# A change to a kernel

A Trainium2 kernel in raw Bass. Each change is traced through the code before it is run; then its result is given, and at the end why.

## The inputs

From the reference program:

~~~python
D_MODEL = 1024
BATCH = 1
SEQ = 256
DEPTH = 2
N_MIXERS = 4
N_CONV = (DEPTH + 3) // N_MIXERS
N_SGU = (DEPTH + 2) // N_MIXERS
N_GDN = (DEPTH + 1) // N_MIXERS
N_MLA = DEPTH // N_MIXERS
N_DENSE = (DEPTH + 1) // 2
N_MOE = DEPTH // 2
DEEPNORM_ALPHA = (2 * DEPTH) ** 0.25
DEEPNORM_BETA = (8 * DEPTH) ** -0.25
CONV_WIDTH = 31
SGU_CHUNK = 128
SGU_GROUPS = 8
SGU_HALF = 2 * D_MODEL
GDN_HEADS = 8
GDN_DK = 128
GDN_DV = 128
GDN_CONV = 4
GDN_CHUNK = 64
GDN_QKV = 2 * GDN_HEADS * GDN_DK + GDN_HEADS * GDN_DV
GDN_PROJ = GDN_QKV + GDN_HEADS * GDN_DV + 2 * GDN_HEADS
MLA_HEADS = 8
MLA_Q_RANK = 512
MLA_KV_RANK = 256
MLA_NOPE = 128
MLA_ROPE = 64
MLA_V = 128
ROPE_THETA = 10000.0
Q_BLOCK = 128
FFN_HIDDEN = 7 * D_MODEL // 2
N_EXPERTS = 8
TOP_K = 2
MOE_BLOCK = 256
kernel_name = "hybrid_conv_sgu_gdn_mla_moe_deepnorm_adaln"
~~~

The reference program's inputs, by name, type and shape:

~~~text
x: float32 [1, 256, 1024]
c: float32 [1, 1024]
positions: int32 [1, 256]
ada_w: float32 [2, 1024, 6144]
ada_b: float32 [2, 6144]
ln_g: float32 [2, 2, 1024]
ln_b: float32 [2, 2, 1024]
conv_w_in: float32 [1, 1024, 2048]
conv_dw: float32 [1, 31, 1024]
conv_dw_b: float32 [1, 1024]
conv_ln_g: float32 [1, 1024]
conv_ln_b: float32 [1, 1024]
conv_w_out: float32 [1, 1024, 1024]
sgu_w_in: float32 [1, 1024, 4096]
sgu_b_in: float32 [1, 4096]
sgu_ln_g: float32 [1, 2048]
sgu_ln_b: float32 [1, 2048]
sgu_w_s: float32 [1, 8, 128, 128]
sgu_b_s: float32 [1, 8, 128]
sgu_w_out: float32 [1, 2048, 1024]
gdn_w_in: float32 [0, 1024, 4112]
gdn_conv: float32 [0, 4, 3072]
gdn_a_log: float32 [0, 8]
gdn_dt_bias: float32 [0, 8]
gdn_norm_g: float32 [0, 128]
gdn_w_out: float32 [0, 1024, 1024]
mla_w_in: float32 [0, 1024, 832]
mla_q_norm_g: float32 [0, 512]
mla_kv_norm_g: float32 [0, 256]
mla_w_uq: float32 [0, 512, 1536]
mla_w_ukv: float32 [0, 256, 2048]
mla_w_out: float32 [0, 1024, 1024]
ffn_w_in: float32 [1, 1024, 7168]
ffn_w_out: float32 [1, 3584, 1024]
moe_router: float32 [1, 1024, 8]
moe_w_in: float32 [1, 8, 1024, 7168]
moe_w_out: float32 [1, 8, 3584, 1024]
~~~

## The kernel

This version passes the check below. Parts that the changes do not touch are left out, as marked.

~~~python
from contextlib import ExitStack
import concourse.bass as bass
from concourse import mybir
ALU = mybir.AluOpType
ACT = mybir.ActivationFunctionType
F32 = mybir.dt.float32
F32R = mybir.dt.float32r
I32 = mybir.dt.int32
U32 = mybir.dt.uint32
P = 128
BANK = 512
SLOTS = 7
UNIT = 2048
HALF = UNIT // 2
def hybrid_trunk(nc, x, c, ada_w, ada_b, ln_g, ln_b, conv_w_in, conv_dw, conv_dw_b, conv_ln_g,
                 conv_ln_b, conv_w_out, sgu_w_in, sgu_b_in, sgu_ln_g, sgu_ln_b, sgu_w_s, sgu_b_s,
                 sgu_w_out, ffn_w_in, ffn_w_out, moe_router, moe_w_in, moe_w_out, out):
    _, S, D = x.shape
    NT = S // P
    KC = D // P
    F = ffn_w_out.shape[1]
    NJ = F // BANK
    FC = F // P
    E = moe_router.shape[2]
    TAPS = conv_dw.shape[1]
    PADL = TAPS - 1
    HS = sgu_w_out.shape[1]
    HC = HS // P
    G = sgu_w_s.shape[1]
    GW = HS // G
    DEPTH = ada_w.shape[0]
    ALPHA = (2 * DEPTH) ** 0.25
    SEG = 6
    ADB = SEG * D // BANK
    XS = 32
    CAP = P + XS
    NCOL = E + 4
# ... lines 38 to 45 stand in the diff
        return w.rearrange("(k p) n -> p k n", p=P)[:, 4 * kh:4 * kh + 4, col:col + BANK]
    def out_unit(w, m):
        return w.rearrange("(k p) n -> p k n", p=P)[:, 2 * m:2 * m + 2, :]
    units, ada_at, split_at = [], [], []
    def add_ada(layer, b):
        for kh in range(2):
            ada_at.append(len(units))
            units.append(("ada", len(ada_at) - 1, in_unit(ada_w[layer], b * BANK, kh)))
    def add_split(ap):
        split_at.append(len(units))
        units.append(("split", len(split_at) - 1, ap))
    for b in range(4):
        add_ada(0, b)
    for blk in range(2):
        for col in (D, 0):
            for kh in range(2):
# ... lines 62 to 85 left out
    with ExitStack() as ctx:
        def sem(name):
            return ctx.enter_context(nc.semaphore(name))
# ... lines 89 to 98 left out
        ident = sb("ident", [P, P])
# ... lines 100 to 103 left out
        vcols = sb("vcols", [P, P])
# ... lines 105 to 110 left out
        wsT = sb("wsT", [P, G, P])
        bsT = sb("bsT", [P, G])
# ... lines 113 to 118 left out
        ps = ctx.enter_context(nc.psum_tensor("ps", [P, 8, BANK], F32))
        ARENA = 80
        sb("arena", [P, ARENA * 256])
        base = nc.sbuf_base - ARENA * 1024
        def at(kib, name, shape, dt=F32):
            return nc.alloc_sbuf_tensor_at(name, shape, dt, offset=int(base + kib * 1024))
        hT_hi = at(0, "hT_hi", [P, KC, S], F32R)
        hT_lo = at(8, "hT_lo", [P, KC, S], F32R)
        ztmp_early = at(8, "ztmp_early", [P, NT, D])
        ztmp_late = at(24, "ztmp_late", [P, NT, D])
        h32 = at(16, "h32", [P, KC, S])
        ypad = at(24, "ypad", [P, KC, PADL + S])
        ycv = at(34, "ycv", [P, KC, S])
        ysq = at(42, "ysq", [P, KC, S])
        y_hi = at(50, "y_hi", [P, KC, S], F32R)
        y_lo = at(58, "y_lo", [P, KC, S], F32R)
        sig = at(66, "sig", [P, 4, S])
# ... lines 136 to 141 stand in the diff
        dwrow = at(43, "dwrow", [TAPS, D])
        bsrow = at(47, "bsrow", [G, P])
        wsr = at(50, "wsr", [P, G, P])
        wsm = at(54, "wsm", [P, G, P])
        f_sil = at(16, "f_sil", [P, NT, BANK])
        f_hid = at(20, "f_hid", [P, NT, BANK])
        hid_hi = at(24, "hid_hi", [P, FC, S], F32R)
        hid_lo = at(52, "hid_lo", [P, FC, S], F32R)
        vv = at(24, "vv", [P, NT, HS])
        uu = at(40, "uu", [P, NT, HS])
        s_lng = at(56, "s_lng", [P, HS])
        s_lnb = at(64, "s_lnb", [P, HS])
        brow = at(72, "brow", [P, 2, BANK])
        uT_hi = at(0, "uT_hi", [P, HC, S], F32R)
        uT_lo = at(56, "uT_lo", [P, HC, S], F32R)
# ... lines 157 to 175 left out
        def small(name, cols, dt=F32):
            t = nc.alloc_sbuf_tensor_at(name, [P, *cols], dt, offset=base + small_at[0])
# ... lines 178 to 197 left out
        before = small("before", [E])
# ... lines 199 to 203 left out
        meta = small("meta", [XF + 1 + NCOL])
        metai = small("metai", [XF + 1 + NCOL], I32)
        landed = [sem(f"landed{i}") for i in range(SLOTS)]
        x_landed, vec_landed, misc_landed = sem("x_landed"), sem("vec_landed"), sem("misc_landed")
        rows_landed, gb_landed = sem("rows_landed"), sem("gb_landed")
        sln_landed = sem("sln_landed")
        brow_landed = [sem("brow_landed0"), sem("brow_landed1")]
        stored = sem("stored")
        lo_seen = sem("lo_seen")
        consts, pool_step, ws_masked = sem("consts"), sem("pool_step"), sem("ws_masked")
        hi_ready, lo_ready, half_used = sem("hi_ready"), sem("lo_ready"), sem("half_used")
        ada_used, ada_copied, ada_sums, ada_out = sem("ada_used"), sem("ada_copied"), sem("ada_sums"), sem("ada_out")
        vec_ps, vec_out, ws_ps, ws_out = sem("vec_ps"), sem("vec_out"), sem("ws_ps"), sem("ws_out")
        csil_ready, modb_ready, iota_ready = sem("csil_ready"), sem("modb_ready"), sem("iota_ready")
        pad_zero = sem("pad_zero")
# ... lines 219 to 224 stand in the diff
        y_done, ab_ready, rows_used = sem("y_done"), sem("ab_ready"), sem("rows_used")
        silu_out, hid_out, hidT_ps, hidT_hi, hidT_lo = (
            sem(n) for n in ("silu_out", "hid_out", "hidT_ps", "hidT_hi", "hidT_lo"))
        zb_out, gelu_out, vvar, vdev, v_normed, v_scaled, v_ready, sv_ps, gated, uT_ps, uT_hi_out, \
            uT_lo_out = (
            sem(n) for n in ("zb_out", "gelu_out", "vvar", "vdev", "v_normed", "v_scaled", "v_ready", "sv_ps", "gated", "uT_ps",
                             "uT_hi_out", "uT_lo_out"))
        logit_ps, mdif, mgate, mask_ready, rank_ps, meta_ready = (
            sem(n) for n in ("logit_ps", "mdif", "mgate", "mask_ready", "rank_ps", "meta_ready"))
        oneh_out, pick_ready, picked_ps, xe32_out, xe_hi_out, xe_ready = (
            sem(n) for n in ("oneh_out", "pick_ready", "picked_ps", "xe32_out", "xe_hi_out",
                             "xe_ready"))
        ggT_ps, ggT_out, ye_ready, spread_ps, acc_out = (
            sem(n) for n in ("ggT_ps", "ggT_out", "ye_ready", "spread_ps", "acc_out"))
        dve_step, dve_turn, dve_last = sem("dve_step"), sem("dve_turn"), sem("dve_last")
# ... lines 240 to 251 left out
        def _(sp):
# ... lines 253 to 257 left out
            for pos, (kind, n, src) in enumerate(units):
# ... lines 259 to 264 left out
                dst = ring[:, pos % SLOTS, :].rearrange("p (k n) -> p k n", k=src.shape[1])
                sp.dma_start(dst, src).then_inc(landed[pos % SLOTS], 16)
# ... lines 267 to 270 left out
            def expert(e, i, wholly):
                for u in range(FFU):
                    h = 2 * (MOE + u - SLOTS) + 2
                    if wholly is None:
                        sp.wait_ge(half_used, i * (2 * FFU) + h)
                    else:
                        sp.wait_ge(lo_ready, i * (2 * FFU) + h)
                        sp.sem_inc(lo_seen, 1)
                        sp.wait_ge(half_used, (i * (2 * FFU) + wholly[u >= SLOTS]) + (h - 4))
# ... lines 280 to 286 left out
                    dst = ring[:, u % SLOTS, :].rearrange("p (k n) -> p k n", k=k)
                    sp.dma_start(dst, src).then_inc(landed[u % SLOTS], 16)
# ... lines 289 to 298 left out
                    e = sp.value_load(metai[0:1, bass.ds(i - E, 1)], min_val=0, max_val=E - 1)
                    expert(e, i, freed(i))
                sp.nop()
            for t in range(NT):
                sp.wait_ge(x_ready, 2 * 3 + t + 1)
                sp.dma_start(out[0, tok(t), :], xs[:, t, :]).then_inc(stored, 16)
            sp.wait_ge(stored, 16 * NT)
        @block.gpsimd
        def _(pool):
            pool.memset(ident[:, :], 0.0).then_inc(pool_step, 1)
            pool.memset(ones[:, :], 1.0).then_inc(pool_step, 1)
            pool.memset(tri[:, :], 0.0).then_inc(pool_step, 1)
            pool.memset(sel4[:, :], 0.0).then_inc(pool_step, 1)
            pool.iota(iota_i[:, :], pattern=[[1, CAP]], base=0, channel_multiplier=0).then_inc(pool_step, 1)
            pool.wait_ge(pool_step, 5)
            pool.affine_select(out=ident[:, :], in_=ident[:, :], compare_op=ALU.not_equal, fill=1.0, base=0,
# ... lines 315 to 334 stand in the diff
                for t in range(NT):
                    pool.tensor_tensor(dst[:, t, :], xs[:, t, :], lng[:, :], ALU.mult).then_inc(pool_step, 1)
                pool.wait_ge(pool_step, 5 + NT * (q + 1))
                for t in range(NT):
                    pool.tensor_tensor(dst[:, t, :], dst[:, t, :], lnb[:, :], ALU.add).then_inc(rows_used, 1)
            def norm_rows(q):
                pool.wait_ge(rows_used, NT * q)
                pool.dma_start(lng[:, :], ln_g[q // 2, q % 2].partition_broadcast(P)).then_inc(rows_landed, 16)
                pool.dma_start(lnb[:, :], ln_b[q // 2, q % 2].partition_broadcast(P)).then_inc(rows_landed, 16)
            affine(0, xs)
            norm_rows(1)
            pool.dma_start(g1row[:, :], ada_b[1, 2 * D:3 * D].partition_broadcast(P)).then_inc(gb_landed, 16)
            pool.wait_ge(x_ready, 4)
            pool.dma_start(s_lng[:, :], sgu_ln_g[0].partition_broadcast(P)).then_inc(sln_landed, 16)
            pool.dma_start(s_lnb[:, :], sgu_ln_b[0].partition_broadcast(P)).then_inc(sln_landed, 16)
            for q in range(8):
# ... lines 351 to 358 left out
                if q in (5, 6):
# ... lines 360 to 362 left out
                    pool.tensor_tensor(vv[:, t, :], vv[:, t, :], s_lng[:, :], ALU.mult).then_inc(v_scaled, 1)
                    pool.wait_ge(v_scaled, t + 1)
                    pool.tensor_tensor(vv[:, t, :], vv[:, t, :], s_lnb[:, :], ALU.add).then_inc(v_ready, 1)
            affine(2, acc)
            norm_rows(3)
            def gate_slots(item, n):
                pool.wait_ge(oneh_out, n)
                pool.tensor_tensor(ggate[:, :, :], oneh[:, :, 0:P], gcol[:, :, item].broadcast_to([P, NT, P]), ALU.mult)
                for t in range(NT):
                    op = pool.tensor_tensor(ggx[:, t, :].rearrange("p (g n) -> p g n", g=4),
                                            oneh[:, t:t + 1, P:CAP].broadcast_to([P, 4, XS]),
                                            gcol[:, t:t + 1, item].broadcast_to([P, 4, XS]), ALU.mult)
# ... lines 375 to 384 left out
        def _(pe):
# ... lines 386 to 410 left out
            def turn_x(q, t):
                if q:
                    pe.wait_ge(x_ready, 2 * (q - 1) + t + 1)
                for k in range(KC):
                    mm = nc.tensor.transpose(ps[:, XB[t] + k // 4, (k % 4) * P:(k % 4 + 1) * P],
                                             xs[:, t, tok(k)], ident[:, :])
                mm.then_inc(xT_ps, 1)
            def out_unit_rows(h, hb, a_hi, a_lo, kc, nt, first, last, extra=None):
                pe.wait_ge(lo_ready, h + 1)
                for t in range(nt):
                    for dh in range(2):
                        mm = three(ps[:, YB[t] + dh, :], a_hi[:, kc, tok(t)], a_lo[:, kc, tok(t)],
                                   w_hi[:, hb, dh * BANK:(dh + 1) * BANK], w_lo[:, hb, dh * BANK:(dh + 1) * BANK],
                                   first, last)
                if extra is not None:
                    mm = extra_out(extra, hb % 2, kc)
                mm.then_inc(half_used, 1)
# ... lines 428 to 434 left out
            def in_unit_rows(h, hb, a_hi, a_lo, k0, nt, bank, extra=None):
# ... lines 436 to 440 left out
                mm.then_inc(half_used, 1)
            def first_block(h0, q):
                for t in range(NT):
                    pe.wait_ge(h_ready, 2 * q + t + 1)
                    for s in range(4):
# ... lines 446 to 450 left out
                        if t:
                            mm.then_inc(half_used, 1)
            def last_rows(h0, a_hi, a_lo, n):
                for t in range(NT):
                    for s in range(4):
# ... lines 456 to 464 left out
                        if t:
                            mm.then_inc(half_used, 1)
# ... lines 467 to 481 left out
            def swiglu(h0, c0, nt, a_hi, a_lo, hid, e_hi, e_lo, after, extra=False):
                for u in range(FFU):
# ... lines 484 to 487 left out
                    elif nt == NT and u >= FFU - 2:
                        if u == FFU - 2:
                            last_rows(h0 + (2 * FFU - 4), e_hi, e_lo, FC)
                    elif u < INU:
# ... lines 492 to 505 left out
                    if u % 4 == 1 and 5 <= u <= INU + 1:
# ... lines 507 to 509 left out
                        for t in range(nt):
                            for f in range(4):
                                mm = nc.tensor.transpose(ps[:, 4 + t, f * P:(f + 1) * P], hid[:, t, tok(f)],
                                                         ident[:, :])
                        if nt == 1:
                            mm = nc.tensor.transpose(ps[:, 5, 0:P], hidx[:, :], ident[:, :])
# ... lines 516 to 519 left out
            nc.tensor.transpose(ps[:, 6, 0:P], vecs[:, :], ident[:, :])
            nc.tensor.transpose(ps[:, 6, P:P + 48], vecs2[:, :], ident[0:48, 0:48]).then_inc(vec_ps, 1)
            pe.wait_ge(misc_landed, 64)
            for k in range(KC):
                nc.tensor.transpose(ps[:, 5, TAPS * k:TAPS * (k + 1)], dwrow[:, tok(k)], ident[0:TAPS, 0:TAPS])
            nc.tensor.transpose(ps[:, 5, 256:256 + G], bsrow[:, :], ident[0:G, 0:G]).then_inc(vec_ps, 1)
            pe.wait_ge(csil_ready, 1)
            pe.wait_ge(vec_out, 3)
# ... lines 528 to 531 left out
            for n in range(4):
# ... lines 533 to 537 left out
                if n == 0:
                    pe.wait_ge(ws_masked, 1)
                    for g in range(G):
                        mm = nc.tensor.transpose(ps[:, g // 4, (g % 4) * P:(g % 4 + 1) * P], wsm[:, g, :], ident[:, :])
                    mm.then_inc(ws_ps, 1)
            pe.wait_ge(h_ready, 2)
            pe.wait_ge(ws_out, 1)
            pe.wait_ge(ada_out, 4)
            for i in range(8):
                blk, part, kh = i // 4, (i % 4) // 2, i % 2
                if blk and kh == 0:
                    pe.wait_ge(glu_out if part else sig_out, 1)
                for s in range(2):
                    h = 2 * i + s
                    pe.wait_ge(lo_ready, h + 1)
                    for ch in range(4):
                        for kk in range(2):
                            k = 4 * kh + 2 * s + kk
                            w = slice(kk * BANK + ch * P, kk * BANK + (ch + 1) * P)
                            mm = three(ps[:, 4 * part + ch, 0:S], w_hi[:, h % 4, w], w_lo[:, h % 4, w],
                                       hT_hi[:, k, :], hT_lo[:, k, :], k == 0, k == KC - 1)
                    mm.then_inc(half_used, 1)
# ... lines 560 to 578 stand in the diff
                if ch % 4 == 0:
                    pe.wait_ge(squared, ch // 4 + 1)
                mm = nc.tensor.matmul(ps[:, 5, 0:S], ones[:, :], ysq[:, ch, :], start=(ch == 0), stop=(ch == KC - 1))
            mm.then_inc(var_ps, 1)
            pe.wait_ge(ada_out, ADB)
            pe.wait_ge(y_ready, 1)
            for kc in range(KC - 4):
                h = 2 * CONV_OUT + kc
                out_unit_rows(h, h % 4, y_hi, y_lo, kc, NT, kc == 0, False)
            pe.wait_ge(y_ready, 2)
            last_rows(2 * FFN - 4, y_hi, y_lo, KC)
            turn_x(1, 0)
            def ada_between(u):
                if u < INU and u % 2 and u // 2 < ADB:
                    ada_rows(ADB + u // 2, 6)
# ... lines 594 to 609 left out
            for t in range(NT):
# ... lines 611 to 613 left out
                for g in range(G):
# ... lines 615 to 617 left out
            for r in range(2 * NT * 2):
# ... lines 619 to 622 left out
                for f in range(4):
                    mm = nc.tensor.transpose(ps[:, XB[t] + m % 2, f * P:(f + 1) * P],
                                             uu[:, t, tok(4 * m + f)], ident[:, :])
# ... lines 626 to 661 left out
                        if extra:
                            mm = nc.tensor.matmul(ps[:, SB[t][dh], :], ggT[:, NT + t, :], yex[:, cols],
                                                  start=False, stop=True)
                mm.then_inc(spread_ps, 1)
            def spread_last(flag):
                with pe.If(flag > 0):
                    spread(True)
                with pe.Else():
                    spread(False)
                pe.nop()
            pe.wait_ge(pick_ready, 1)
            pick()
            pe.wait_ge(meta_ready, 1)
            items = pe.value_load(metai[0:1, 4:5], min_val=E, max_val=NCOL - 1)
            with pe.Fori(0, items) as i:
# ... lines 677 to 683 stand in the diff
                        pe.wait_ge(acc_out, i + 1)
                        for t in range(NT):
                            nc.tensor.transpose(ps[:, 6, tok(t)], ggate[:, t, :], ident[:, :])
                        for t in range(NT):
                            mm = nc.tensor.transpose(ps[:, 6, tok(NT + t)], ggx[:, t, :], ident[:, :])
                        mm.then_inc(ggT_ps, 1)
                    if u == INU + 3:
                        pe.wait_ge(pick_ready, i + 2)
                        pick()
                    if u == INU - 1:
                        pe.wait_ge(ggT_out, i + 1)
                pe.wait_ge(xe_ready, i * 2 + 2)
                h0, c0 = i * (2 * FFU) + 2 * MOE, i * NJ + NJ
                with pe.If(is_extra > 0):
                    pe.wait_ge(ye_ready, i + 1)
# ... lines 699 to 702 left out
            pe.wait_ge(ye_ready, items + 1)
            spread_last(pe.value_load(metai[0:1, bass.ds(items + XF, 1)], min_val=0, max_val=1))
        @block.scalar
        def _(act):
# ... lines 707 to 711 left out
            def split_unit(n):
                pos = split_at[n]
                for s in range(2):
                    h = 2 * n + s
                    if h >= 4:
                        act.wait_ge(half_used, h - 3)
# ... lines 718 to 723 left out
            def modulate(q, gain, shift, tiles=(0, 1)):
                for t in tiles:
# ... lines 726 to 728 left out
                    elif t == 0:
                        act.wait_ge(ab_ready, q)
                    for k in range(KC):
                        op = nc.scalar.activation(h32[:, k, tok(t)], ps[:, XB[t] + k // 4, (k % 4) * P:(k % 4 + 1) * P],
                                                  ACT.Identity, bias=shift[:, k:k + 1], scale=gain[:, k:k + 1])
# ... lines 734 to 744 left out
            def swiglu(h0, c0, nt, unit, sil, e_hi, after):
                for u in range(FFU):
                    unit(u)
                    if u % 4 == 3 and u < INU:
                        j = (u - 3) // 4
                        act.wait_ge(half_used, h0 + 2 * (4 * j + 2))
# ... lines 751 to 763 left out
                                                      ps[:, 4 + t, :].rearrange("p (k n) -> p k n", k=4), ACT.Copy)
                        op.then_inc(hidT_hi, 1)
                    after(u)
            act.dma_start(dwrow[:, :], conv_dw[0]).then_inc(misc_landed, 16)
            act.dma_start(bsrow[:, :], sgu_b_s[0]).then_inc(misc_landed, 16)
            act.dma_start(wsr[:, :, :], sgu_w_s[0].rearrange("g t s -> t g s")).then_inc(misc_landed, 16)
            act.dma_start(router[:, :, :], moe_router[0].rearrange("(k p) e -> p k e", p=P)).then_inc(misc_landed, 16)
            act.wait_ge(vec_out, 1)
            nc.scalar.activation(csil[:, :, :], vcols[:, 96:104].unsqueeze(2).broadcast_to([P, KC, 32]), ACT.Silu)\
                .then_inc(csil_ready, 1)
            for n in range(4):
                ada_copy(n, 6)
                if n == 1:
                    act.wait_ge(ws_ps, 1)
                    nc.scalar.activation(wsT[:, :, :], ps[:, 0:2, :].rearrange("p b (g n) -> p (b g) n", g=4), ACT.Copy)\
                        .then_inc(ws_out, 1)
# ... lines 780 to 785 stand in the diff
                    blk = i // 4
                    act.wait_ge(half_used, 8 * blk + 4)
# ... lines 788 to 803 stand in the diff
                    .then_inc(squared, 1)
            act.wait_ge(cvar, 1)
            nc.scalar.activation(cst[:, 2, :], cst[:, 1, :], ACT.Sqrt).then_inc(cdev, 1)
            for i in range(2):
                split_unit(CONV_OUT + i)
            for hf in range(2):
                act.wait_ge(normed, hf + 1)
                for ch in range(4 * hf, 4 * hf + 4):
                    op = nc.scalar.activation(ysq[:, ch, :], ycv[:, ch, :], ACT.Silu,
                                              bias=vcols[:, 120 + ch:121 + ch], scale=vcols[:, 112 + ch:113 + ch])
                op.then_inc(cact, 1)
            for i in range(2, 4):
                split_unit(CONV_OUT + i)
            next_stage(0, FFN)
            def ffn_unit(u):
                if u >= 2:
# ... lines 820 to 829 left out
                                     z[:, :, (q % 4) * BANK:(q % 4 + 1) * BANK], ACT.Gelu).then_inc(gelu_out, 1)
            for i in range(2, 18):
                split_unit(SGU + i)
                if i % 2:
                    gelu((i - 3) // 2)
                if i in (10, 12):
                    t = (i - 10) // 2
                    act.wait_ge(vvar, t + 1)
                    nc.scalar.activation(dev[:, t:t + 1], var[:, t:t + 1], ACT.Sqrt).then_inc(vdev, 1)
            for r in range(8):
                t, m = r % 2, r // 2
                act.wait_ge(uT_ps, r + 1)
                nc.scalar.activation(uT_hi[:, 4 * m:4 * m + 4, tok(t)],
                                     ps[:, XB[t] + m % 2, :].rearrange("p (k n) -> p k n", k=4), ACT.Copy)\
                    .then_inc(uT_hi_out, 1)
            for m in range(2, HC // 2):
                split_unit(SGU_OUT + m)
            def moe_unit(i):
                def unit(u):
                    for s in range(2):
                        act.wait_ge(half_used, i * (2 * FFU) + (2 * (MOE + u) + s - 3))
                        split(u % SLOTS, i * (16 * FFU // SLOTS) + 16 * ((MOE_AT + u) // SLOTS + 1), None,
                              (2 * u + s) % 4, s == 0)
                return unit
            deviation(2, 0)
            modulate(3, ab[:, 2, 0, :], ab[:, 2, 1, :], (0,))
            deviation(2, 1)
            modulate(3, ab[:, 2, 0, :], ab[:, 2, 1, :], (1,))
            act.wait_ge(mdif, 1)
            nc.scalar.activation(tgate[:, :, 0:1], tdif[:, :, :], ACT.Sigmoid, scale=-1.0).then_inc(mgate, 1)
            nc.scalar.activation(tgate[:, :, 1:2], tdif[:, :, :], ACT.Sigmoid).then_inc(mgate, 1)
            def modulate_item():
                for k in range(KC):
                    op = nc.scalar.activation(xe32[:, k, :], ps[:, PB[k // 3], (k % 3) * CAP:(k % 3) * CAP + P],
                                              ACT.Identity, bias=ab[:, 2, 1, k:k + 1], scale=ab[:, 2, 0, k:k + 1])
                op.then_inc(xe32_out, 1)
            act.wait_ge(picked_ps, 1)
# ... lines 867 to 886 left out
        def _(dve):
# ... lines 888 to 892 left out
            def split_unit(n):
                for s in range(2):
                    h = 2 * n + s
                    dve.wait_ge(hi_ready, h + 1)
                    if h >= 4:
                        dve.wait_ge(half_used, h - 3)
# ... lines 899 to 901 left out
            def ada_take(n, bank):
                layer, b = n // ADB, n % ADB
                dve.wait_ge(ada_sums, n + 1)
                if b // 2 in (2, 5):
# ... lines 906 to 908 left out
                    op = nc.vector.scalar_tensor_tensor(out=row, in0=ps[:, bank, :], scalar=1.0, in1=row,
                                                        op0=ALU.add, op1=ALU.add)
                else:
                    op = nc.vector.tensor_tensor(mods[:, layer, b // 2, 4 * (b % 2):4 * (b % 2) + 4],
                                                 ps[:, bank, 4 * b:4 * b + 4],
                                                 modb[:, 48 * layer + 4 * b:48 * layer + 4 * b + 4], ALU.add)
# ... lines 915 to 920 left out
            def merge(q, layer, sh, sc):
                link(nc.vector.tensor_tensor(ab[:, q, 0, :], lncols[:, 0, q, :], mods[:, layer, sc, :], ALU.mult))
                link(nc.vector.tensor_tensor(ab[:, q, 1, :], lncols[:, 1, q, :], mods[:, layer, sc, :], ALU.mult))
                nc.vector.tensor_tensor(ab[:, q, 1, :], ab[:, q, 1, :], mods[:, layer, sh, :], ALU.add)\
                    .then_inc(ab_ready, 1)
            def variance(t, row, width, ready):
# ... lines 927 to 931 left out
                nc.vector.tensor_scalar(var[:, t:t + 1], mv[:, t, 1:2], 1e-5, None, ALU.add).then_inc(ready, 1)
            def standardise(t, row, out_row, ready, count):
                dve.wait_ge(ready, count)
                link(nc.vector.reciprocal(rstd[:, t:t + 1], dev[:, t:t + 1]))
                return nc.vector.tensor_scalar(out_row, row, mv[:, t, 0:1], rstd[:, t:t + 1], ALU.subtract, ALU.mult)
            def residual(q, t, grow):
                if t == 0:
                    dve.wait_ge(y_done, q + 1)
                else:
                    dve.wait_ge(half_used, 2 * (FFN, SGU, MOE)[q])
                ztmp = ztmp_late if q == 2 else ztmp_early
                y = ps[:, YB[t]:YB[t] + 2, :].rearrange("p a b -> p (a b)")
                link(nc.vector.tensor_tensor(ztmp[:, t, :], y, grow, ALU.mult))
                if q:
                    dve.wait_ge(rows_used, NT * (q - 1) + t + 1)
                link(nc.vector.scalar_tensor_tensor(out=xs[:, t, :], in0=xs[:, t, :], scalar=ALPHA,
                                                    in1=ztmp[:, t, :], op0=ALU.mult, op1=ALU.add))
# ... lines 949 to 958 left out
            def swiglu(h0, c0, nt, unit, sil, hid, e_hi, e_lo, after):
                for u in range(FFU):
                    unit(u)
                    if u % 4 == 1 and 5 <= u <= INU + 1:
                        j = (u - 5) // 4
                        dve.wait_ge(half_used, h0 + 2 * (4 * j + 4))
                        dve.wait_ge(silu_out, c0 + (j + 1))
                        dve.wait_ge(hidT_ps, c0 + j)
                        op = nc.vector.tensor_tensor(hid[:, 0:nt, :], ps[:, 2:2 + nt, :], sil[:, 0:nt, :], ALU.mult)
                        if nt == 1:
                            op = nc.vector.tensor_tensor(hidx[:, :], ps[:, 3, 0:P], silx[:, :], ALU.mult)
# ... lines 970 to 979 left out
            nc.vector.memset(ypad[:, :, 0:PADL], 0.0).then_inc(pad_zero, 1)
# ... lines 981 to 985 left out
            nc.vector.tensor_copy(vcols[:, :], ps[:, 6, 0:P]).then_inc(vec_out, 1)
            link(nc.vector.tensor_copy(lncols[:, :, :, :], ps[:, 6, P:P + 48].rearrange("p (v q k) -> p v q k", v=2, q=3)))
            dve.wait_ge(vec_ps, 2)
            nc.vector.tensor_copy(dwT[:, :, :], ps[:, 5, 0:KC * TAPS].rearrange("p (c k) -> p c k", c=KC))\
                .then_inc(vec_out, 1)
            nc.vector.tensor_copy(bsT[:, :], ps[:, 5, 256:256 + G]).then_inc(vec_out, 1)
            dve.wait_ge(vec_out, 3)
            link(nc.vector.tensor_copy(modb[:, :], vcols[:, 0:96]))
            for layer in range(2):
                for seg in (1, 4):
                    col = modb[:, 48 * layer + 8 * seg:48 * layer + 8 * seg + 8]
                    op = nc.vector.tensor_scalar(col, col, 1.0, None, ALU.add)
# ... lines 998 to 1004 left out
            def glu(blk):
                dve.wait_ge(sig_out, blk + 1)
                dve.wait_ge(half_used, 8 * blk + 8)
                nc.vector.tensor_tensor(ypad[:, 4 * blk:4 * blk + 4, PADL:], ps[:, 4:8, 0:S], sig[:, :, :],
                                        ALU.mult).then_inc(glu_out, 1)
            def taps(channels, first, last):
                for k in range(first, last):
                    for ch in channels:
                        src, w = ypad[:, ch, k:k + S], dwT[:, ch, k:k + 1]
                        if k == 0:
                            op = nc.vector.tensor_scalar(ycv[:, ch, :], src, w, vcols[:, 104 + ch:105 + ch],
                                                         ALU.mult, ALU.add)
                        else:
                            dve.wait_ge(dve_step, tap_step[ch])
                            op = nc.vector.scalar_tensor_tensor(out=ycv[:, ch, :], in0=src, scalar=w,
                                                                in1=ycv[:, ch, :], op0=ALU.mult, op1=ALU.add)
                        steps[0] += 1
                        op.then_inc(dve_step, 1)
                        tap_step[ch] = steps[0]
            def taps_done(channels):
                dve.wait_ge(dve_step, max(tap_step[ch] for ch in channels))
                nc.vector.memset(cst[:, 3, 0:1], 0.0).then_inc(taps_out, len(channels))
            tap_step = {}
            for i in range(2, 6):
                split_unit(i)
            glu(0)
            dve.wait_ge(glu_out, 1)
            dve.wait_ge(pad_zero, 1)
            taps((0, 1), 0, 4)
            split_unit(6)
            taps((0, 1), 4, 8)
            split_unit(7)
            taps((0, 1), 8, 12)
            glu(1)
            dve.wait_ge(glu_out, 2)
            taps((0, 1), 12, 20)
            ada_take(4, 1 + 4 % 3)
            taps((0, 1), 20, TAPS)
            ada_take(5, 1 + 5 % 3)
# ... lines 1044 to 1052 stand in the diff
            link(nc.vector.tensor_scalar(cst[:, 0, :], ps[:, 4, 0:S], 1.0 / D, None, ALU.mult))
            for hf in range(2):
                part = ycv[:, 4 * hf:4 * hf + 4, :]
                nc.vector.tensor_tensor(part, part, cst[:, 0:1, :].broadcast_to([P, 4, S]), ALU.subtract)\
                    .then_inc(centred, 1)
            dve.wait_ge(var_ps, 1)
            nc.vector.tensor_scalar(cst[:, 1, :], ps[:, 5, 0:S], 1.0 / D, 1e-5, ALU.mult, ALU.add).then_inc(cvar, 1)
            dve.wait_ge(cdev, 1)
            dve.wait_ge(centred, 2)
            link(nc.vector.reciprocal(cst[:, 3, :], cst[:, 2, :]))
            for hf in range(2):
                part = ycv[:, 4 * hf:4 * hf + 4, :]
                nc.vector.tensor_tensor(part, part, cst[:, 3:4, :].broadcast_to([P, 4, S]), ALU.mult)\
                    .then_inc(normed, 1)
            for i in range(2):
                split_unit(CONV_OUT + i)
# ... lines 1069 to 1089 left out
            def add_bias(q):
                dve.wait_ge(half_used, 2 * (SGU + 2 * q + 2))
                dve.wait_ge(brow_landed[q % 2], 16 * (q // 2 + 1))
                z = vv if q < 4 else uu
                for t in range(NT):
                    op = nc.vector.tensor_tensor(z[:, t, (q % 4) * BANK:(q % 4 + 1) * BANK],
                                                 ps[:, 2 * (q % 2) + t, :], brow[:, q % 2, :], ALU.add)
# ... lines 1097 to 1106 left out
            for t in range(NT):
                dve.wait_ge(sv_ps, t + 1)
                dve.wait_ge(gelu_out, 8)
                for g in range(G):
                    u_g = uu[:, t, g * GW:(g + 1) * GW]
                    op = nc.vector.scalar_tensor_tensor(
                        out=u_g, in0=ps[:, (0 if t else 4) + g // 2, (g % 2) * GW:(g % 2 + 1) * GW],
                        scalar=bsT[:, g:g + 1], in1=u_g, op0=ALU.add, op1=ALU.mult)
# ... lines 1115 to 1148 left out
            nc.vector.tensor_tensor(mask[:, :, :], mask1[:, :, :], mask2[:, :, :], ALU.add).then_inc(mask_ready, 1)
            dve.wait_ge(mgate, 2)
            for t in range(NT):
                op = nc.vector.tensor_scalar(gate1[:, t, :], mask1[:, t, :], tgate[:, t, 0:1], None, ALU.mult)
            link(op)
            for t in range(NT):
                op = nc.vector.scalar_tensor_tensor(out=gate[:, t, :], in0=mask2[:, t, :], scalar=tgate[:, t, 1:2],
                                                    in1=gate1[:, t, :], op0=ALU.mult, op1=ALU.add)
            dve.wait_ge(rank_ps, 1)
            dve.wait_ge(mask_ready, 1)
            for t in range(NT):
                op = nc.vector.scalar_tensor_tensor(out=rank1[:, t, :], in0=ps[:, 7, t * E:(t + 1) * E], scalar=1.0,
                                                    in1=mask[:, t, :], op0=ALU.add, op1=ALU.mult)
# ... lines 1162 to 1164 left out
            def choose(item):
                line = iota[:, :].unsqueeze(1).broadcast_to([P, NT, CAP])
                nc.vector.tensor_tensor(oneh[:, :, :], line, dest[:, :, item].broadcast_to([P, NT, CAP]),
                                        ALU.is_equal).then_inc(oneh_out, 1)
            def modulate_extra(step, n):
                dve.wait_ge(xe32_out, n)
                gain, shift = (ab[:, 2, v, :].unsqueeze(2).broadcast_to([P, KC, XS]) for v in range(2))
                for b in range(3):
                    k = slice(3 * b, min(3 * b + 3, KC))
                    picked = ps[:, PB[b], 0:(k.stop - k.start) * CAP].rearrange("p (k n) -> p k n", n=CAP)
                    op = nc.vector.tensor_tensor(xx[:, k, :], picked[:, :, P:CAP], gain[:, k, :], ALU.mult)
                step(op)
                nc.vector.tensor_tensor(xx[:, :, :], xx[:, :, :], shift, ALU.add).then_inc(xe_ready, 1)
            def take_rows():
                for g in range(4):
                    q, cols = slice(32 * g, 32 * g + 32), slice(g * (D // 4), (g + 1) * (D // 4))
                    nc.vector.tensor_tensor(yex[q, cols], ps[q, 1, 0:D // 4], g2row[q, 1, cols], ALU.mult)
                nc.vector.tensor_tensor(ye[:, :], ps[:, 6:8, :].rearrange("p a b -> p (a b)"), g2row[:, 1, :],
                                        ALU.mult).then_inc(ye_ready, 1)
            def add_rows():
                for t in range(NT):
                    for dh in range(2):
                        a = acc[:, t, dh * BANK:(dh + 1) * BANK]
                        op = nc.vector.tensor_tensor(a, ps[:, SB[t][dh], :], a, ALU.add)
# ... lines 1189 to 1193 left out
            for s in range(3):
                link(nc.vector.tensor_tensor(over[:, s + 1, E:], over[:, s, E:], over[:, s, E - 2 ** s:2 * E - 2 ** s],
                                             ALU.add))
            nc.vector.tensor_scalar(meta[:, 4:5], over[:, 3, 2 * E - 1:2 * E], float(E), None, ALU.add)
            link(nc.vector.tensor_tensor(before[:, :], over[:, 3, E:], over[:, 0, E:], ALU.subtract))
            for m in range(3):
                op = nc.vector.scalar_tensor_tensor(out=oh[:, m, :], in0=before[:, :], scalar=float(m),
                                                    in1=over[:, 0, E:], op0=ALU.is_equal, op1=ALU.mult)
            link(op)
            for m in range(3):
                op = nc.vector.tensor_tensor_reduce(junk[:, 5 * m, :], oh[:, m, :], iota[:, 0:E], 1.0, 0.0, ALU.mult,
                                                    ALU.add, meta[:, m:m + 1])
# ... lines 1206 to 1211 left out
            for m in range(3):
                for t in range(NT):
                    nc.vector.tensor_tensor_reduce(junk[:, 5 * m + 1 + 2 * t, :], oh[:, m, :], excess[:, t, :], 1.0,
                                                   -1.0, ALU.mult, ALU.add, dest[:, t, E + m:E + m + 1])
                    op = nc.vector.tensor_tensor_reduce(junk[:, 5 * m + 2 + 2 * t, :], oh[:, m, :], gate[:, t, :], 1.0,
                                                        0.0, ALU.mult, ALU.add, gcol[:, t, E + m:E + m + 1])
            link(op)
            dve.wait_ge(rows_used, 3 * NT)
            link(nc.vector.tensor_scalar(acc[:, :, :], acc[:, :, :], ALPHA, None, ALU.mult))
            dve.wait_ge(meta_ready, 1)
            items = dve.value_load(metai[0:1, 4:5], min_val=E, max_val=NCOL - 1)
            TURN = 1
            with dve.Fori(0, items) as i:
                turn = [0]
                def step(ins):
                    turn[0] += 1
                    ins.then_inc(dve_turn, 1)
                    dve.wait_ge(dve_turn, i * TURN + turn[0])
                def unit(u):
                    for s in range(2):
                        hb = (2 * u + s) % 4
                        dve.wait_ge(hi_ready, i * (2 * FFU) + (2 * (MOE + u) + s + 1))
                        dve.wait_ge(half_used, i * (2 * FFU) + (2 * (MOE + u) + s - 3))
# ... lines 1235 to 1241 stand in the diff
                        dve.wait_ge(spread_ps, i + 1)
                        add_rows()
                    if u == INU - 1:
                        dve.wait_ge(ggT_ps, i + 1)
                        choose(bass.ds(i + 1, 1))
                    if u == INU + 5:
                        modulate_extra(step, i + 2)
                swiglu(i * (2 * FFU) + 2 * MOE, i * NJ + NJ, 1, unit, e_sil, e_hid, eh_hi, eh_lo, between)
                assert turn[0] == TURN
            dve.wait_ge(half_used, items * (2 * FFU) + 2 * MOE)
            take_rows()
            dve.wait_ge(spread_ps, items + 1)
            add_rows()
            dve.wait_ge(acc_out, items + 1)
            for t in range(NT):
                variance(t, acc[:, t, :], D, var_ready)
            dve.wait_ge(rows_landed, 128)
            for t in range(NT):
                link(standardise(t, acc[:, t, :], xs[:, t, :], dev_ready, 6 + t + 1))
                link(nc.vector.tensor_tensor(xs[:, t, :], xs[:, t, :], lng[:, :], ALU.mult))
                nc.vector.tensor_tensor(xs[:, t, :], xs[:, t, :], lnb[:, :], ALU.add).then_inc(x_ready, 1)
# ... lines 1263 to 1281 left out
~~~

## The check

Each version is built for the chip and then run in the instruction-level simulator with its race detector on. The run must end, and the outputs must be finite and agree with the reference within bounds. A version can fail by a data race, a semaphore race, a deadlock, NaN or inf, wrong values, a read of memory that it has not written, or a refusal by the build. The simulator fills memory that was never written with NaN and refuses most reads of bytes that still belong to an earlier tile.

## Change 1, to the kernel above

~~~diff
--- before.py
+++ after.py
@@ -38,8 +38,8 @@
     INU = 4 * NJ
     OUTU = FC // 2
     FFU = INU + OUTU
-    DVE_CH = 5
-    DIAGS = (KC - DVE_CH) * TAPS
+    POOL_CH = (2, 3)
+    PE_CH = 7
     assert S <= 2 * CAP and E * CAP >= S and 4 * (CAP + 1) > 2 * S
     assert NT == 2 and KC == 8 and FC % 4 == 0 and FFU % SLOTS == 0 and SEG * D // P == 48
     def in_unit(w, col, kh):
@@ -136,6 +136,7 @@
         dwT = at(70, "dwT", [P, KC, TAPS])
         diag = at(71, "diag", [P, 8, P])
         cst = at(75, "cst", [P, 4, S])
+        prod = at(16, "prod", [P, 4, S])
         vecs = at(42, "vecs", [P, P])
         vecs2 = at(42.5, "vecs2", [48, P])
         iota_i = at(58, "iota_i", [P, CAP], I32)
@@ -219,6 +220,7 @@
         xT_ps, h32_out, h_ready = sem("xT_ps"), sem("h32_out"), sem("h_ready")
         sig_out, glu_out, diag_ready, diag_used = sem("sig_out"), sem("glu_out"), sem("diag_ready"), sem("diag_used")
         taps_out, dconv_out = sem("taps_out"), sem("dconv_out")
+        tap_product, tap_added = sem("tap_product"), sem("tap_added")
         mean_ps, centred, squared, var_ps, cvar, cdev, normed, cact, y_ready = (
             sem(n) for n in ("mean_ps", "centred", "squared", "var_ps", "cvar", "cdev", "normed", "cact", "y_ready"))
         var_ready, dev_ready, x_ready = sem("var_ready"), sem("dev_ready"), sem("x_ready")
@@ -315,20 +317,30 @@
                                pattern=[[-1, P]], channel_multiplier=1).then_inc(consts, 1)
             pool.affine_select(out=tri[:, :], in_=tri[:, :], compare_op=ALU.is_ge, fill=1.0, base=0,
                                pattern=[[-1, P]], channel_multiplier=1).then_inc(consts, 1)
+            pool.wait_ge(misc_landed, 64)
+            pool.affine_select(out=wsm[:, :, :], in_=wsr[:, :, :], compare_op=ALU.is_ge, fill=0.0, base=0,
+                               pattern=[[0, G], [-1, P]], channel_multiplier=1).then_inc(ws_masked, 1)
+            pool.wait_ge(vec_out, 2)
+            def diagonal(n):
+                if n >= 8:
+                    pool.wait_ge(diag_used, n - 7)
+                pool.tensor_tensor(diag[:, n % 8, :], ident[:, :], dwT[:, PE_CH, n:n + 1].broadcast_to([P, P]),
+                                   ALU.mult).then_inc(diag_ready, 1)
+            for n in range(8):
+                diagonal(n)
+            pool.wait_ge(half_used, 4)
             for row, seg, layer in ((g1row[:, :], 2, 0), (g2row[:, 0, :], 5, 0), (g2row[:, 1, :], 5, 1)):
                 pool.dma_start(row, ada_b[layer, seg * D:(seg + 1) * D].partition_broadcast(P)).then_inc(gb_landed, 16)
             pool.dma_start(lng[:, :], ln_g[0, 0].partition_broadcast(P)).then_inc(rows_landed, 16)
             pool.dma_start(lnb[:, :], ln_b[0, 0].partition_broadcast(P)).then_inc(rows_landed, 16)
-            pool.wait_ge(misc_landed, 64)
-            pool.affine_select(out=wsm[:, :, :], in_=wsr[:, :, :], compare_op=ALU.is_ge, fill=0.0, base=0,
-                               pattern=[[0, G], [-1, P]], channel_multiplier=1).then_inc(ws_masked, 1)
-            pool.wait_ge(vec_out, 2)
-            for n in range(DIAGS):
-                ch, k = DVE_CH + n // TAPS, n % TAPS
-                if n >= 8:
-                    pool.wait_ge(diag_used, n - 7)
-                pool.tensor_scalar(diag[:, n % 8, :], ident[:, :], dwT[:, ch, k:k + 1], None,
-                                   ALU.mult).then_inc(diag_ready, 1)
+            for n in range(2 * (TAPS - 1)):
+                ch = POOL_CH[n % 2]
+                pool.wait_ge(tap_product, n + 3)
+                if n >= 2:
+                    pool.wait_ge(tap_added, n - 1)
+                pool.tensor_tensor(ycv[:, ch, :], ycv[:, ch, :], prod[:, n % 4, :], ALU.add).then_inc(tap_added, 1)
+                if n % 2 and 8 + n // 2 < TAPS:
+                    diagonal(8 + n // 2)
             def affine(q, dst):
                 pool.wait_ge(rows_landed, 32 * (q + 1))
                 pool.wait_ge(xT_ps, 2 * (q + 1) + 2)
@@ -560,19 +572,19 @@
             pe.wait_ge(glu_out, 2)
             for n in range(4, ADB):
                 ada_rows(n, 0)
-                for m in range(DIAGS * (n - 4) // 8, DIAGS * (n - 3) // 8):
-                    ch, k = DVE_CH + m // TAPS, m % TAPS
-                    pe.wait_ge(diag_ready, m + 1)
-                    nc.tensor.matmul(ps[:, ch, 0:S], diag[:, m % 8, :], ypad[:, ch, k:k + S],
+                for k in range(TAPS * (n - 4) // 8, TAPS * (n - 3) // 8):
+                    pe.wait_ge(diag_ready, k + 1)
+                    nc.tensor.matmul(ps[:, PE_CH, 0:S], diag[:, k % 8, :], ypad[:, PE_CH, k:k + S],
                                      start=(k == 0), stop=(k == TAPS - 1)).then_inc(diag_used, 1)
                 pe.wait_ge(ada_out, n - 2)
                 ada_finish(n, 1 + n % 3)
-            order = (0, 1, 5, 6, 7, 2, 3, 4)
-            for n, ch in enumerate(order):
+            for n, ch in enumerate((0, 1, PE_CH, *POOL_CH, 4, 5, 6)):
                 if n in (0, 5):
                     pe.wait_ge(taps_out, 2 if n == 0 else 5)
                 if n == 2:
-                    pe.wait_ge(dconv_out, KC - DVE_CH)
+                    pe.wait_ge(dconv_out, 1)
+                if n == 3:
+                    pe.wait_ge(tap_added, 2 * (TAPS - 1))
                 mm = nc.tensor.matmul(ps[:, 4, 0:S], ones[:, :], ycv[:, ch, :], start=(n == 0), stop=(n == KC - 1))
             mm.then_inc(mean_ps, 1)
             for ch in range(KC):
@@ -677,7 +689,7 @@
                 was_extra = pe.value_load(metai[0:1, bass.ds(i + XF, 1)], min_val=0, max_val=1)
                 is_extra = pe.value_load(metai[0:1, bass.ds(i + (XF + 1), 1)], min_val=0, max_val=1)
                 def between(u):
-                    if u == 1:
+                    if u == 2:
                         pe.wait_ge(ye_ready, i + 1)
                         spread_last(was_extra)
                     if u == 4:
@@ -780,6 +792,21 @@
             modulate(0, mods[:, 0, 1, :], mods[:, 0, 0, :])
             split_unit(0)
             split_unit(1)
+            tap = [0]
+            def tap_products(last):
+                for k in range(tap[0], last):
+                    for m, ch in enumerate(POOL_CH):
+                        n = 2 * k + m - 2
+                        if k == 0:
+                            act.wait_ge(glu_out, 1)
+                            act.wait_ge(pad_zero, 1)
+                        elif n >= 4:
+                            act.wait_ge(tap_added, n - 3)
+                        dst = prod[:, n % 4, :] if k else ycv[:, ch, :]
+                        bias = 0.0 if k else vcols[:, 104 + ch:105 + ch]
+                        nc.scalar.activation(dst, ypad[:, ch, k:k + S], ACT.Identity, bias=bias,
+                                             scale=dwT[:, ch, k:k + 1]).then_inc(tap_product, 1)
+                tap[0] = max(tap[0], last)
             for i in range(2, 8):
                 split_unit(i)
                 if i % 4 == 3:
@@ -788,16 +815,13 @@
                     if blk:
                         act.wait_ge(glu_out, 1)
                     nc.scalar.activation(sig[:, :, :], ps[:, 0:4, 0:S], ACT.Sigmoid).then_inc(sig_out, 1)
-            done = 0
             for n in range(4, ADB + 1):
                 if n < ADB:
                     ada_copy(n, 0)
-                while (done + 1) * TAPS <= DIAGS * (n - 4) // 8:
-                    ch = DVE_CH + done
-                    done += 1
-                    act.wait_ge(diag_used, done * TAPS)
-                    nc.scalar.activation(ycv[:, ch, :], ps[:, ch, 0:S], ACT.Identity, bias=vcols[:, 104 + ch:105 + ch])\
-                        .then_inc(dconv_out, 1)
+                    tap_products(TAPS * (n - 3) // 8)
+            act.wait_ge(diag_used, TAPS)
+            nc.scalar.activation(ycv[:, PE_CH, :], ps[:, PE_CH, 0:S], ACT.Identity, bias=vcols[:, 104 + PE_CH:105 + PE_CH])\
+                .then_inc(dconv_out, 1)
             for hf in range(2):
                 act.wait_ge(centred, hf + 1)
                 nc.scalar.activation(ysq[:, 4 * hf:4 * hf + 4, :], ycv[:, 4 * hf:4 * hf + 4, :], ACT.Square)\
@@ -1044,9 +1068,9 @@
             taps_done((0, 1))
             for n in range(6, ADB):
                 k = TAPS * (n - 6) // 6
-                taps((2, 3, 4), k, TAPS * (n - 5) // 6)
+                taps((4, 5, 6), k, TAPS * (n - 5) // 6)
                 ada_take(n, 1 + n % 3)
-            taps_done((2, 3, 4))
+            taps_done((4, 5, 6))
             dve.wait_ge(ada_out, ADB)
             merge(0, 0, 3, 4)
             dve.wait_ge(mean_ps, 1)
@@ -1235,7 +1259,7 @@
                         nc.vector.tensor_tensor(w_lo[:, hb, :], ring[:, u % SLOTS, s * HALF:(s + 1) * HALF],
                                                 w_hi[:, hb, :].bitcast(F32), ALU.subtract).then_inc(lo_ready, 1)
                 def between(u):
-                    if u == 0:
+                    if u == 1:
                         dve.wait_ge(half_used, i * (2 * FFU) + 2 * MOE)
                         take_rows()
                     if u == 3:
~~~

### Trace

1. Hunks in order.
 - Constants: `DVE_CH`/`DIAGS` become `POOL_CH = (2, 3)`, `PE_CH = 7`.
 - `prod = at(16, "prod", [P, 4, S])`: arena 16 to 20 KiB, over `h32` (16 to 24) and `f_sil`.
 - Semaphores `tap_product`, `tap_added`.
 - Pool: `ws_masked` and 8 diagonals move ahead of the row DMAs; `wait_ge(half_used, 4)` added; a 60-trip add loop for channels 2, 3.
 - PE: diagonal matmuls for channel 7 only (bank 7); new mean order and waits.
 - PE `between`: spread from u == 1 to u == 2.
 - ACT: `tap_products`; `dconv_out` once.
 - DVE: taps on (4, 5, 6).
 - DVE `between`: `take_rows` from u == 0 to u == 1.

2. Channel coverage. DVE makes 0, 1, 4, 5, 6; Pool and ACT 2, 3; PE 7. The mean order `(0, 1, PE_CH, *POOL_CH, 4, 5, 6)` has eight distinct entries. `taps_done((0, 1))` raises `taps_out` to 2, `taps_done((4, 5, 6))` to 5; PE waits 2 at n = 0 and 5 at n = 5 (channel 4). Counts agree.

3. Product numbering. For k = 0, n = -2 and -1, writing `ycv` and raising `tap_product` to 1 and 2. For k = 1, n = 0, 1 raise it to 3, 4. For k = 30, n = 58, 59 raise it to 62. Pool trip n waits n + 3: trip 0 waits 3, trip 59 waits 62. Channel at n is `POOL_CH[n % 2]`; ACT's m equals n % 2. Does trip 0 see the seed of channel 2? Count 3 on the in-order ACT queue includes it. The increments are attached to ACT instructions of one FIFO engine.

4. Slot reuse and accumulation. ACT at n = 4 waits `tap_added` >= 1, so add 0 has read slot 0; at n = 59 it waits 56, and add 55 is the last reader of slot 3. Pool add n reads `ycv[ch]` written by add n - 2; it waits `tap_added` >= n - 1, the (n-1)th increment being add n - 2. Could another increment meet that count early? Add n - 1 is issued before it, and the Trainium skill's GPSIMD page lets each core start the next instruction once its own share is done; cores are not mutually joined. Yet each instruction's completion needs all eight cores, each running in order, so completions follow issue order. For per-partition work, core k also reads its own lanes. The wait closes it.

5. ACT progress and deadlock. Loop n = 4..11 (ADB = 6*1024/512 = 12) calls `tap_products(31*(n-3)//8)`: 3, 7, 11, 15, 19, 23, 27, 31 at n = 11; n = 12 skips. All 31 taps are made. At n = 4: k = 0..2, products n up to 3, no wait on `tap_added`. At n = 5, k = 3 gives n = 4, needing add 0. Pool must then have reached its add loop: it passes `vec_out` 2, eight diagonals without waits, `half_used` >= 4, and DMA issues. PE raises `half_used` to 16 in the GLU phase independently of Pool, except for Pool's opening constants and `ws_out`, which needs `ws_masked`, now earlier on Pool. Earlier waits of Pool on ACT: `misc_landed` 64 was already needed. No loop there.

6. Pool's diagonal inside the loop. At n odd, `diagonal(8 + n // 2)`: n = 1 gives 8, n = 45 gives 30; all 31 occur. Diagonal 8 waits `diag_used` >= 1. PE at loop n = 4 runs k in range(0, 3), n = 5 range(3, 7), n = 6 range(7, 11), last n = 11 range(27, 31). PE at n = 6 reaching k = 8 needs diagonal 8, which needs Pool add 1, tap_product 4: ACT made 6 after its n = 4. Diagonal 10 (PE n = 6) needs add 5, tap_product 8, made in ACT's n = 5 iteration (k to 6, 14 products). ACT enters n = 5 through `ada_copy(5)`, needing PE's `ada_rows(5)`, already issued. PE n = 7 needs diagonal 14, add 13, product 16; ACT after n = 6 has 22. PE n = 11 needs diagonal 30, add 45, product 48; ACT after n = 10 has 54. PE n also waits `ada_out` n - 2, satisfied by DVE's `ada_take` of n - 3. DVE's taps do not wait on Pool. ACT's product waits need adds; e.g. ACT n = 6 ends k = 10, n = 19, needing add 15 → 16 adds; add 15 is followed by `diagonal(15)`, which needs `diag_used` 8, PE k = 7, in PE's n = 6. That needs `ada_rows(6)`; `ada_copy` body is left out, and it is what ACT does for n = 6 before these products. Does PE's loop n = 6 need ACT's later work? Only `diag_ready`; `ada_finish` before it in n = 5 waits `ada_out` 3 and presumably `ada_copied` 6, issued by ACT before the products of n = 5. For ACT n = 11: k to 30, n = 59, needing add 55; add 45's diagonal 30 needs `diag_used` 23, PE k = 22, n = 9. No circle.

7. Old `diag` reads: `diag` slot n % 8 is rewritten only after `diag_used` >= n - 7. In-order PE completions hold it. Operand legality: `dwT[:, PE_CH, n:n + 1].broadcast_to([P, P])` is a [P, 1] slice broadcast along the free dim; Pool on SBUF, legal. `vec_out` >= 2: increments are vcols, dwT, bsT on DVE, in order; 2 implies dwT. The wait existed before.

8. ACT reads `dwT` and `vcols`. ACT itself waits printed `vec_out` 1 (vcols) only. Who orders dwT before ACT's read? ACT waits `glu_out` >= 1, raised by DVE's `glu(0)`, after dwT on DVE's strict FIFO; DVE additionally passes `wait_ge(vec_out, 3)` before that. `pad_zero` >= 1 is waited for the left pad. `glu_out` 1 covers channels 0..3, thus 2 and 3. Closed.

9. `prod` at 16..20 KiB over `h32`, [8, 256] fp32, whose readers are the DVE making `hT_lo` (and possibly others). First write n = 0 follows `glu_out` >= 1 on ACT; GLU needs PE matmuls that consumed `hT_lo`, after `h_ready` 2, hence after the DVE reads of `h32`. Later users: `h32` for q = 1 is written by ACT in `modulate`, after PE's mean, which waited `tap_added` 60. `f_sil` is also later. `ada` matmuls do not name this place. Does anything else live at 16..20 during the conv? `ztmp_early` is 8..16; `ypad` begins at 24. Clear in the printed map; other names are elided.

10. `ycv` 34..42 against early tenants: `vecs` is at 42; `dwrow` 43, `wsr` 50. `diag` at 71..75 and `dwT` 70..71; `sig` is 66..70. Early diagonals now run before the row DMAs, but they still follow `consts`? `ident` is Pool-written by the first `affine_select` with `consts`; the diagonals read all columns per partition, each core its own lanes. The old order had the same pair without a printed wait, but intermediate instructions remained: tri select, wsm select, and `vec_out` 2, which derives from PE transposes that read `ident`, so `ident` was complete. Closed.

11. Row DMAs delayed until `half_used` >= 4. `gb_landed` is consumed by `ada_take` for segments 2 and 5, b // 2 = 2 at n = 4 and 5, on DVE after GLU. PE reaches `half_used` 4 in its first conv units, needing `h_ready`, `ws_out`, `ada_out` 4 and `lo_ready` up to 4. If ada units 0..3 used `gb_landed`, there would be a circle; they are segments 0 and 1, not (2, 5). `rows_landed` is first used in `affine(0)`. Clear.

12. Bank 7 as the diagonal accumulator: PE writes bank 7 after `wait_ge(glu_out, 2)`, and DVE's GLU read of banks 4:8 is done. ada banks are 0 and 1..3. ACT reads bank 7 after `diag_used` 31, and `dconv_out` 1 is waited by PE before channel 7. Mean bank 4 and variance bank 5 are now not diagonal outputs. Squares: ACT reads `ycv` after `centred`, after `mean_ps`; centring rewrites channels 2, 3 after PE waited `tap_added` 60.

13. MoE shift. DVE `take_rows` reads `ps[:, 6:8]` and `ps[q, 1]`, raising `ye_ready`; it moves after `unit(1)`. DVE's `unit(1)` waits `half_used` i*2FFU + 2(MOE+1) + s - 3, so at s = 1 2*MOE; no later than the old wait. PE's `spread_last` moves to u = 2 and waits `ye_ready` i + 1. Does PE u = 0, 1 need DVE `unit(2)`? PE units 0 and 1 need `lo_ready` from `unit(0)`, `unit(1)`, ahead of `take_rows`. But could PE overwrite bank 6, 7 or 1 in u = 0 or 1, before `take_rows` has read? FFN in-units write gate/up banks; DVE `swiglu` reads hidden from `ps[:, 2:2+nt]` and with nt = 1 the extra at `ps[:, 3]`, so ACT's gate is at `ps[:, 0:...]` with its extra in bank 1.

14. Is bank 1 written in u = 0? The hidden product uses `ps[:, 2]` and `ps[:, 3, 0:P]` (extra), so the gate pair by symmetry is `ps[:, 0]` and `ps[:, 1, 0:P]`, with in-units u = 0, 1 of each j being the gate (ACT's silu waits `half_used` for 4j + 2, two units). `take_rows` reads `ps[q, 1, 0:D // 4]`, columns 0..255 of bank 1, left by the previous expert. Before the change PE's `between(1)` waited `ye_ready`; where `between` stands relative to unit u's matmuls is in elided lines (`after(u)` ends ACT's body). If it runs after unit u, the old code too let unit 0 and 1 write while `take_rows` ran, which would race with bank 1. So the passing code requires either that `between(1)` precede unit 1 and unit 0 avoid bank 1, or that the extra's gate lies elsewhere or PE waits in an elided line. The printed `pe.wait_ge(xe_ready, i * 2 + 2)` followed by `with pe.If(is_extra > 0): pe.wait_ge(ye_ready, i + 1)` settles it: the extra path waits for `ye_ready` ahead of its swiglu.

15. That wait is fatal to check for deadlock: in the extra path PE waits `ye_ready` i + 1 before unit 0. DVE raises it only in `take_rows`, now after `unit(1)`. `unit(1)` at s = 1 waits `half_used` >= i*2FFU + 2*MOE, the previous item's last half, already issued; s = 0 waits one less. At s = 1 in `unit(1)` hb = 3, so no half of this item is needed. ACT's `moe_unit` waits the same count, and its hi parts for u = 1 come likewise. sp's units 0 and 1 fill from earlier halves. So `take_rows` is reached without PE's new work. No cycle.

16. Non-extra path: units 0 and 1 write bank 0 only (the extra is what uses bank 1), while `take_rows` reads 1, 6, 7. The spread at u = 2 writes `SB` banks, before DVE `add_rows` at u == 3, which waits `spread_ps` i + 1. DVE `unit(2)`, `unit(3)` precede it: `unit(3)` s = 1 needs `half_used` 2*(MOE+2), units 0 and 1, ahead of the spread or reached without DVE beyond `unit(1)`. PE's u = 2 may need `lo_ready` from `unit(2)`, which waits halves of unit 0. No cycle. SB banks against up-projection banks 2 and 3 at u = 2: `SB` is elided; `add_rows` reads at u == 3 while PE passes into u = 3. PE u = 4 waits `acc_out` and rewrites bank 6, so `SB` has bank 6 or waits for slot reasons; bank 2/3 membership cannot be told.

17. Weighing. The riskiest new access is Pool's add on `prod` and `ycv` against ACT's products, closed by `tap_product` n + 3 and `tap_added` n - 3. The moved `take_rows` is ordered by the extra path's `ye_ready` wait. The residue is elided bank placement in the spread. The forecast is a pass.

Verdict before the run: it passes the check (chance of passing: 73 in 100).

### Result

The version failed with a data race.

~~~text
PsumBankConflict: PSUM bank conflict (core 0): Activation READ(ps) and the earlier DVE READ(ps) both use PSUM bank 1, partitions 0-31, and nothing orders them: the earlier instruction is DVE instruction #593 and engine Activation is only synchronized with DVE instructions through #592.
Prior Instruction I-9976 : DVE TensorTensor wait:S[half_used]>=R[DVE_tmp_9971] out=[dt.float32@yex_97_set:[[1024, 32], [1, 256]]] in=[dt.float32@ps_set+512:[[4096, 32], [1, 256]], dt.float32@g2row_set+1024:[[2048, 32], [1, 256]]] op=AluOpType.mult 
Current Instruction I-8245 : ACT Activation out=[dt.float32@silx_98_set:[[128, 128], [1, 128]]] in=[dt.float32@ps_set+512:[[4096, 128], [1, 128]], 0, 1, 0] func=ActivationFunctionType.Silu  update:S[silu_out]++1
~~~

## Trying a fix

DVE #593, the `yex` multiply in `take_rows`, and Activation's `Silu` into `silx` both read PSUM bank 1, partitions 0-31. Activation is synchronized only through DVE #592. Its silu at u = 3 waits `half_used` for units 0 and 1, whose matmuls need only the `lo_ready` of DVE `unit(0)` and `unit(1)`. With `take_rows` at u == 0, the `lo_ready` of `unit(1)` came after it; `if u == 1:` puts it after both units. PE's `ye_ready` wait under `is_extra > 0` leaves the other branch uncovered, and `spread_last` at u == 2 comes after unit 1. A repair can order `take_rows` before the silu. Waiting for `ye_ready` on Activation does so and keeps both moves; a PE wait before unit 1 would also hold back its matmuls.

~~~diff
--- before.py
+++ after.py
@@ -871,4 +871,6 @@
             def moe_unit(i):
                 def unit(u):
+                    if u == 3:
+                        act.wait_ge(ye_ready, i + 1)
                     for s in range(2):
                         act.wait_ge(half_used, i * (2 * FFU) + (2 * (MOE + u) + s - 3))
~~~

`unit(3)` precedes the silu on Activation, and `take_rows` of item i raises `ye_ready` to i + 1 after its bank reads, so both branches are ordered. DVE reaches it using only the hi parts of units 0 and 1 and halves of the previous item, so no cycle appears. A later increment follows the counted ones on DVE. The risks are that `moe_unit` likely serves only the item loop, and that elided `SB` banks may hide another conflict. Chance of passing: 83 in 100.

The patched version passed the check.

The run confirms that the added wait removes the reported conflict and shows no second fault; the patched version was not run on a chip. It cures the fault and keeps both moves. It gives up ACT's freedom to split unit 3 before `take_rows` ends. "need only the `lo_ready`" is false: PE also waits for `xe_ready` at `i * 2 + 2`. The silu's own line is left out, so its place rests on the printed wait. The lines in which PE waits for the `lo_ready` of these units are left out too; the message, which has Activation synchronized with DVE through #592 and not #593, agrees with such a wait.

## Why change 1 failed

The rule that decides the case is in the message and in the Trainium skill's PSUM page: two engines on one bank and quadrant at once collide, read against read included. In the first kernel `take_rows()` ran at u == 0, ahead of `unit(1)`, so ACT's `half_used` wait covered it. On a chip, overlapping reads raise `PSUM_COLLISION` and mostly return wrong data; whether they overlap in time was not run.

The trace in hindsight. Step 16 went wrong: "units 0 and 1 write bank 0 only (the extra is what uses bank 1), while `take_rows` reads 1, 6, 7." It tested PE writes alone and took ACT to leave bank 1 untouched when no extra exists. Step 14 had already placed the extra gate in bank 1 and ACT's silu after units 0 and 1. DVE's printed product with `silx` stands under `if nt == 1`, not under the runtime flag, so its ACT producer was to be expected on every item. Step 14's claim that the wait under `is_extra` "settles it" covers one branch only. Its "the old code too let unit 0 and 1 write while `take_rows` ran" is false for unit 1: there `take_rows` came before DVE's `unit(1)`, whose `lo_ready` PE needs for unit 1, as step 13 says. That is the order which the move took away.

Step 13 compared the moved block's own wait and PE, but not what the move took away from ACT. Following ACT's `half_used` wait back to DVE would have shown the gap. Step 17's "The moved `take_rows` is ordered by the extra path's `ye_ready` wait" repeats that error, and the forecast of a pass rests on it. Step 15's finding of no cycle stands: DVE reaches `take_rows` using the hi parts of units 0 and 1 and halves of the previous item.

To carry over. When a PSUM read moves past an instruction whose increment other engines wait on, recheck every engine that relied on that increment to come after the read. Count read against read in one bank and quadrant, and check the branch in which a conditional wait is skipped.
